# A change to a kernel

A Trainium2 kernel in raw Bass. Each change is traced through the code before it is run; then its result is given, and at the end why.

## The inputs

From the reference program:

~~~python
D_MODEL = 1024
BATCH = 1
SEQ = 512
DEPTH = 2
N_MIXERS = 2
N_RET_LAYERS = (DEPTH + 1) // 2
N_CONV_LAYERS = DEPTH // 2
RET_HEADS = 4
RET_DK = 256
RET_DV = 512
RET_QK = RET_HEADS * RET_DK
RET_V = RET_HEADS * RET_DV
RET_IN = 2 * RET_QK + 2 * RET_V
RET_CHUNK = 128
ROPE_BASE = 10000.0
CONV_WIDTH = 31
MOE_GROUPS = 4
MOE_EXPERTS_PER_GROUP = 8
MOE_EXPERTS = MOE_GROUPS * MOE_EXPERTS_PER_GROUP
MOE_TOPK = 2
MOE_FF = 512
MOE_BLOCK = 128
NORM_EPS = 1e-6
kernel_name = "hybrid_retention_conformer_hmoe"
_drawn_inputs = setup_inputs
def setup_inputs(seed: int = 0) -> dict:
    key = jax.random.key(seed)
    ks = iter(jax.random.split(key, 32))
    D = D_MODEL
    f32 = jnp.float32
    def nrm(shape, scale):
        return jax.random.normal(next(ks), shape, f32) * scale
    x = jax.random.normal(next(ks), (BATCH, SEQ, D), f32)
    offs = jax.random.randint(next(ks), (BATCH, 1), 0, 1024, dtype=jnp.int32)
    positions = (jnp.arange(SEQ, dtype=jnp.int32)[None, :] + offs).astype(jnp.int32)
    return {
        "x": x,
        "positions": positions,
        "norm_mix_g": 1.0 + nrm((DEPTH, D), 0.01),
        "norm_ffn_g": 1.0 + nrm((DEPTH, D), 0.01),
        "ret_w_in": nrm((N_RET_LAYERS, D, RET_IN), D ** -0.5),
        "ret_head_g": 1.0 + nrm((N_RET_LAYERS, RET_V), 0.01),
        "ret_w_out": nrm((N_RET_LAYERS, RET_V, D), RET_V ** -0.5),
        "conv_w_pw1": nrm((N_CONV_LAYERS, D, 2 * D), D ** -0.5),
        "conv_b_pw1": nrm((N_CONV_LAYERS, 2 * D), 0.01),
        "conv_w_dw": nrm((N_CONV_LAYERS, CONV_WIDTH, D), CONV_WIDTH ** -0.5),
        "conv_b_dw": nrm((N_CONV_LAYERS, D), 0.01),
        "conv_ln_g": 1.0 + nrm((N_CONV_LAYERS, D), 0.01),
        "conv_ln_b": nrm((N_CONV_LAYERS, D), 0.01),
        "conv_w_pw2": nrm((N_CONV_LAYERS, D, D), D ** -0.5),
        "conv_b_pw2": nrm((N_CONV_LAYERS, D), 0.01),
        "moe_w_rg": nrm((DEPTH, D, MOE_GROUPS), D ** -0.5),
        "moe_b_rg": nrm((DEPTH, MOE_GROUPS), 0.01),
        "moe_w_re": nrm((DEPTH, D, MOE_EXPERTS), D ** -0.5),
        "moe_b_re": nrm((DEPTH, MOE_EXPERTS), 0.01),
        "moe_w_gate": nrm((DEPTH, MOE_EXPERTS, D, MOE_FF), D ** -0.5),
        "moe_w_up": nrm((DEPTH, MOE_EXPERTS, D, MOE_FF), D ** -0.5),
        "moe_w_down": nrm((DEPTH, MOE_EXPERTS, MOE_FF, D), MOE_FF ** -0.5),
        "final_norm_g": 1.0 + nrm((D,), 0.01),
    }
def setup_inputs(seed=0):
    import zlib
    import numpy as np
    out = dict(_drawn_inputs(seed))
    spreads = {}
    factors = {'ret_head_g': 12.794,
     'conv_b_pw1': 3.908,
     'conv_b_dw': 3.539,
     'conv_ln_g': 33.315,
     'conv_ln_b': 32.31,
     'conv_b_pw2': 21.432,
     'moe_b_rg': 15.118,
     'final_norm_g': 32.057,
     'norm_ffn_g': 5.572,
     'moe_b_re': 4.593}
    for name, (base, spread) in spreads.items():
        noise = np.random.default_rng([zlib.crc32(name.encode()), seed]).standard_normal(out[name].shape)
        drawn = base * np.exp(spread * noise) if base else spread * noise
        out[name] = jnp.asarray(drawn.astype(out[name].dtype))
    for name, factor in factors.items():
        out[name] = (out[name] * factor).astype(out[name].dtype)
    return out
~~~

## The kernel

This version passes the check below. Parts that the changes do not touch are left out, as marked.

~~~python
from contextlib import ExitStack
import numpy as np
import concourse.bass as bass
from concourse import mybir
ALU = mybir.AluOpType
ACT = mybir.ActivationFunctionType
F32 = mybir.dt.float32
F32R = mybir.dt.float32r
I32 = mybir.dt.int32
U32 = mybir.dt.uint32
AX = mybir.AxisListType.X
P = 128
S = 512
D = 1024
NT = S // P
KT = D // P
HEADS, DK, DV = 4, 256, 512
QK, RV = HEADS * DK, HEADS * DV
WIDTH = 31
PAD = WIDTH - 1
NG, NPG = 4, 8
NE = NG * NPG
FF = 512
NL = 2
EPS = 1e-6
BLK = 32
QW = D // 4
GRP = 8
NBLK = 72
BIG = 1.0e6
FAR = 1.0e30
SLOT = 4096
NSLOT = 6
NWT = 4
TILES = 8
C_ID, C_TRI, C_ONE, C_IOTA, C_MOD = 0, 128, 256, 384, 456
C_INV, C_QOFF, C_REV4, C_REV32, C_A, C_TOK = 584, 585, 586, 590, 622, 630
NCONST = 638
G_MIX, G_FFN, G_HEAD, B_PW1, B_DW, LN_G, LN_B, W_DW = 0, 16, 32, 48, 64, 72, 80, 88
NPAR = W_DW + KT * WIDTH
SPARE = (NE - 3, NE - 2, NE - 1)
PE_CHANNELS = (2, 3)
DVE_CHANNELS = (0, 1, 4, 5, 6, 7)
SHARED, SHARED_TAPS = 7, 10
TWO_PI = 6.283185307179586
PI = 3.1415925
ROUND = 12582912.0
TURN = (6.28125, 0.0019350051879882812, 3.0199159819567e-07)
class Link:
    def __init__(self, eng, sem):
        self.eng, self.sem, self.n = eng, sem, 0
    def sent(self, ins):
        ins.then_inc(self.sem, 1)
        self.n = self.n + 1
    def wait(self):
        self.eng.wait_ge(self.sem, self.n)
    def done(self, ins):
        self.sent(ins)
        self.wait()
def program(nc, x_in, pos_in, const_in, decay_in, par_in, w_in, w_out, w_pw1, w_pw2, b_pw2,
            w_router, b_router, w_gate, w_up, w_down, g_final, out):
    with ExitStack() as ctx:
        def sb(name, shape, dt=F32):
            return ctx.enter_context(nc.sbuf_tensor(name, shape, dt))
        def sem(name):
            return ctx.enter_context(nc.semaphore(name))
        def sems(name, n):
            return [sem(f"{name}{i}") for i in range(n)]
        def next_tensor():
            return -(-nc.sbuf_base // 32) * 32
        ps = ctx.enter_context(nc.psum_tensor("ps", [P, 8, 512], F32))
# ... lines 72 to 75 left out
        hT = sb("hT", [P, KT, S])
        area_a_at = next_tensor()
        area_a = sb("area_a", [P, 4096])
        area_b = sb("area_b", [P, KT * (S + PAD)])
        area_c_at = next_tensor()
        area_c = sb("area_c", [P, 6144])
        trig = sb("trig", [P, 2, S])
        const = sb("const", [P, NCONST])
        par = sb("par", [P, NPAR])
        wr = sb("wr", [P, NL, KT, NG + NE])
        bias_2 = sb("bias_2", [1, D])
        bias_r = sb("bias_r", [P, NL, NG + NE])
        small = sb("small", [P, 64])
        cum = sb("cum", [P, NE + 2], I32)
        idx = sb("idx", [P, 2, NBLK], I32)
        idx_g = sb("idx_g", [P, GRP], I32)
        idx_s = sb("idx_s", [P, GRP], I32)
# ... lines 93 to 97 left out
        aT_e = sb("aT_e", [P, P])
        def over(name, shape, under, words):
            return nc.alloc_sbuf_tensor_at(name, shape, F32R, offset=under + 4 * words)
        hT_hi = over("hT_hi", [P, KT, S], hT_at, 0)
        w_hi = over("w_hi", [P, NWT, 512], ring_at, 4 * SLOT)
        w_lo = over("w_lo", [P, NWT, 512], ring_at, 4 * SLOT + NWT * 512)
        hT_lo = over("hT_lo", [P, KT, S], ring_at, 5 * SLOT)
        oT_hi = over("oT_hi", [P, NT, S], area_a_at, 2048)
        oT_lo = over("oT_lo", [P, NT, S], area_c_at, 2048)
        ident = const[:, C_ID:C_ID + P]
        tri = const[:, C_TRI:C_TRI + P]
        ones = const[:, C_ONE:C_ONE + P]
        eps = small[:, 0:1]
        ss = small[:, 4:8]
# ... lines 112 to 122 left out
        qT = area_c[:, 0:1024].rearrange("p (d s) -> p d s", d=2)
        kT = area_c[:, 1024:2048].rearrange("p (d s) -> p d s", d=2)
        tmp = area_c[:, 2048:4096].rearrange("p (d s) -> p d s", d=4)
        decay = area_c[:, 4096:6144].rearrange("p (h s) -> p h s", h=HEADS)
        z = area_c[:, 0:4096].rearrange("p (c s) -> p c s", c=KT)
        sig = area_c[:, 4096:5120].rearrange("p (b s) -> p b s", b=2)
        ln_root, ln_scale = sig[:, 0, :], sig[:, 1, :]
# ... lines 130 to 132 left out
        logits = area_b[:, 0:144].rearrange("p (i e) -> p i e", i=NT)
        le = area_b[:, 144:272].rearrange("p (i e) -> p i e", i=NT)
        eq = area_b[:, 272:400].rearrange("p (i e) -> p i e", i=NT)
        onehot = area_b[:, 400:656]
        before = area_b[:, 656:944]
        work = area_b[:, 944:1200].rearrange("p (j e) -> p j e", j=8)
        group_hot = area_b[:, 1200:1216].rearrange("p (i g) -> p i g", i=NT)
        pick, best, second, gate = (area_b[:, 1216 + 4 * n:1220 + 4 * n] for n in range(4))
        rank, base = area_b[:, 1232:1240], area_b[:, 1240:1248]
        ranki, blki = area_b[:, 1248:1256].bitcast(I32), area_b[:, 1256:1264].bitcast(I32)
        count, blocks, upto = area_b[:, 1264:1296].bitcast(I32), area_b[:, 1296:1328], area_b[:, 1328:1360]
        logitsT = area_b[0:NG + NE, 1408:1408 + S]
        spare = [hT[:, :, :].rearrange("p k s -> p (k s)"), area_c[:, 0:SLOT], area_b[:, 0:SLOT]]
        gfin = trig[:, :, :].rearrange("p a s -> p (a s)")
        slot_hot = area_c[:, 0:1024].rearrange("p (j s) -> p j s", j=8)
        block_hot = area_c[:, 1024:1024 + 16 * NBLK].rearrange("p (j b) -> p j b", j=8)
        hg_in = area_a[:, 0:GRP * QW].rearrange("p (b c) -> p b c", b=GRP)
        y_out = area_c[:, 4096:4096 + GRP * QW].rearrange("p (b c) -> p b c", b=GRP)
        xn_dram = [nc.dram_tensor(f"xn_dram{l}", [4 * S, QW], F32, kind="Internal").ap() for l in range(NL)]
        y_dram = [nc.dram_tensor(f"y_dram{l}", [8 * S, QW], F32, kind="Internal").ap() for l in range(NL)]
        slot_loaded = sems("slot_loaded", NSLOT)
        x_loaded = sems("x_loaded", NT)
        const_loaded = sem("const_loaded")
        decay_loaded = sem("decay_loaded")
        par_loaded = sem("par_loaded")
        pos_loaded = sem("pos_loaded")
# ... lines 159 to 165 left out
        pool_link = sem("pool_link")
# ... lines 167 to 171 left out
        hi_ready, lo_ready, tile_used = sem("hi_ready"), sem("lo_ready"), sem("tile_used")
        hThi_ready, hTlo_ready, oTlo_ready = sem("hThi_ready"), sem("hTlo_ready"), sem("oTlo_ready")
        combined = sem("combined")
        trig_arg = sem("trig_arg")
        trig_ready = sem("trig_ready")
        sc_mm, pv_mm, tr_mm = (sem(n) for n in ("sc_mm", "pv_mm", "tr_mm"))
        rot_ready, sT_ready, on_ready, x_added = (
# ... lines 179 to 188 left out
        def both(name):
            return sems(name, NL)
        wts_ready, rstd_ready, logitT_ready, logitT_mm, logit_mm, exp_arg, exp_ready, onehot_ready, rank_mm, cum_ready, spread_ready, idx_mm, idx_ready = (
            both(n) for n in ("wts_ready", "rstd_ready", "logitT_ready", "logitT_mm", "logit_mm", "exp_arg", "exp_ready", "onehot_ready", "rank_mm", "cum_ready",
                              "spread_ready", "idx_mm", "idx_ready"))
        gathered = [sems(f"gathered{l}_", GRP) for l in range(NL)]
# ... lines 195 to 201 left out
        def expert_base(l, s):
            early = sum(slots_of[e % 2][2] == s for e in SPARE)
            return after_ret[s] + l * (16 * (NE // 2 - early) + in_conv[s])
# ... lines 205 to 210 left out
        def tile_column(output, k):
            return (k % 4) * D + (k // 4) * 512 if output else k * 512
        block = ctx.enter_context(nc.Block())
        @block.sync
        def _(sp):
            def load_columns(s, w, k, lo, n, at=0):
                dst = ring[:, s, :].rearrange("p (k c) -> p k c", k=k)[:, :, at:at + n]
                sp.dma_start(dst, w[:, bass.ds(lo, n)].rearrange("(k p) c -> p k c", p=P)) \
                    .then_inc(slot_loaded[s], 16)
            def load_rows(s, w, lo, n):
                k = n // P
                dst = ring[:, s, :].rearrange("p (k c) -> p k c", k=k)
                sp.dma_start(dst, w[bass.ds(lo, n), :].rearrange("(k p) c -> p k c", p=P)) \
                    .then_inc(slot_loaded[s], 16)
            def load_head_qk(h):
                load_columns(0, w_in, KT, h * DK, DK)
                load_columns(0, w_in, KT, h * DK + QK, DK, at=DK)
            for i in range(NT):
                sp.dma_start(x[:, i, :], x_in[i * P:(i + 1) * P, :]).then_inc(x_loaded[i], 16)
            load_head_qk(0)
            load_columns(1, w_in, KT, 2 * QK, DV)
# ... lines 232 to 243 left out
            def first_experts(l, tiles):
                sources = [(w_gate, 0, D), (w_up, 0, D), (w_down, 0, FF), (w_gate, 1, D), (w_up, 1, D), (w_down, 1, FF)]
                for s, (w, e, n) in enumerate(sources):
                    if s < 4:
                        sp.wait_ge(lo_ready, tiles[s])
                    elif s == 4:
                        sp.wait_ge(tile_used, NWT + tiles[4])
                    load_rows(s, w[l, e], 0, n)
# ... lines 252 to 321 left out
        def _(pool):
            def split_lo(n, place, s, at):
                pool.wait_ge(hi_ready, n + 1)
                nc.gpsimd.tensor_tensor(w_lo[:, place, :], ring[:, s, at:at + 512],
                                        w_hi[:, place, :].bitcast(F32), ALU.subtract).then_inc(lo_ready, 1)
            with pool.Fori(0, HEADS) as h:
                for s in range(4):
                    for k in range(TILES):
                        split_lo(4 * TILES * h + (s * TILES + k), k % NWT, s, tile_column(s == 3, k))
            gather_bound, scatter_bound = pool.to_reg(4 * S - 1), pool.to_reg(8 * S - 1)
            for l in range(NL):
                def gather(b):
                    pool.indirect_dma_start(
                        hg_in[:, b, :], None, xn_dram[l],
                        bass.IndirectOffsetOnAxis(ap=idx_g[:, b:b + 1].bitcast(U32), axis=0),
                        bounds_check=gather_bound, oob_is_err=False).then_inc(gathered[l][b], 16)
                def scatter(b):
                    pool.indirect_dma_start(
                        y_dram[l], bass.IndirectOffsetOnAxis(ap=idx_s[:, b:b + 1].bitcast(U32), axis=0),
                        y_out[:, b, :], None, bounds_check=scatter_bound, oob_is_err=False) \
                        .then_inc((scattered_lo if b < GRP // 2 else scattered_hi)[l], 16)
                if l == 1:
                    for n in range(pw1_tiles + 2 * TILES):
# ... lines 345 to 349 left out
                pool.sem_inc(y_free[l], GRP)
                for b in range(GRP):
                    gather(b)
                    if b >= GRP // 2:
                        pool.wait_ge(gathered[l][b - GRP // 2], 16)
                        pool.sem_inc(rows_in[l], 1)
                total = pool.value_load(cum[0:1, NE:NE + 1], min_val=NE, max_val=NBLK - GRP)
                steps = pool.value_load(cum[0:1, NE + 1:NE + 2], min_val=NE // GRP - 1, max_val=NBLK // GRP - 2)
                for b in range(GRP):
                    pool.wait_ge(gathered[l][b], 16)
                with pool.Fori(0, steps) as g:
                    pool.tensor_copy(idx_g[:, :], idx[:, 1, bass.ds(GRP * g + GRP, GRP)]).then_inc(idx_copied[l], 1)
                    pool.tensor_copy(idx_s[:, :], idx[:, 0, bass.ds(GRP * g, GRP)]).then_inc(idx_copied[l], 1)
                    pool.wait_ge(idx_copied[l], 2 * g + 3)
                    for b in range(GRP):
                        ahead = (b + GRP // 2) % GRP
                        pool.wait_ge(gathered[l][ahead], 16 * g + (16 if ahead > b else 32))
                        pool.sem_inc(rows_in[l], 1)
                        pool.wait_ge(staged[l], GRP * g + (b + 1))
# ... lines 369 to 392 left out
        def _(act):
            link = Link(act, act_link)
            def norm_roots(n, x_ready):
                for i in range(NT):
                    x_ready(i)
                    link.done(nc.scalar.activation(xn[:, i, :], x[:, i, :], ACT.Square, accum_out=ss[:, i:i + 1]))
                    nc.scalar.activation(rt[:, i:i + 1], ss[:, i:i + 1], ACT.Sqrt, bias=eps,
                                         scale=1.0 / D).then_inc(root_ready, 1)
            def split_hi(n, place, s, at):
                act.wait_ge(tile_used, n + 1)
                nc.scalar.copy(w_hi[:, place, :], ring[:, s, at:at + 512]).then_inc(hi_ready, 1)
            def norm_hi(n, m, gain):
                for k in range(KT):
                    act.wait_ge(hT_mm, KT * n + k + 1)
                    nc.scalar.activation(hT_hi[:, k, :], ps[:, k, :], ACT.Copy,
                                         scale=par[:, gain + k:gain + k + 1]).then_inc(hThi_ready, 1)
            def turned_x(n):
                for k in range(0, KT, 2):
                    act.wait_ge(hT_mm, KT * n + k + 1)
                    nc.scalar.copy(hT[:, k, :], ps[:, k, :]).then_inc(hT_even, 1)
            def expert_norm(l):
                act.wait_ge(rstd_ready[l], 1)
                for i in range(NT):
                    nc.scalar.activation(xn[:, i, :], x[:, i, :], ACT.Copy, scale=rstd[:, i:i + 1]) \
                        .then_inc(xn_ready, 1)
# ... lines 418 to 432 left out
                        .then_inc(y_ready[l], 1)
                act.wait_ge(y_ready[l], total)
                act.sem_inc(y_ready[l], GRP)
            act.dma_start(const[:, :], const_in).then_inc(const_loaded, 16)
            act.dma_start(par[:, :], par_in).then_inc(par_loaded, 16)
            act.dma_start(area_b[:, 0:S].bitcast(I32), pos_in.partition_broadcast(P)).then_inc(pos_loaded, 16)
            act.dma_start(wr[:, :, :, :], w_router).then_inc(par_loaded, 16)
            act.dma_start(bias_2[:, :], b_pw2).then_inc(par_loaded, 16)
            act.dma_start(bias_r[:, :, :].rearrange("p l e -> p (l e)"), b_router.partition_broadcast(P)) \
                .then_inc(par_loaded, 16)
            act.wait_ge(pad_zero, 1)
            norm_roots(0, lambda i: act.wait_ge(x_loaded[i], 16))
            act.wait_ge(par_loaded, 64)
            norm_hi(0, 0, G_MIX)
            act.wait_ge(trig_arg, 1)
            nc.scalar.activation(trig[:, :, :], trig[:, :, :], ACT.Sin).then_inc(trig_ready, 1)
            with act.Fori(0, HEADS) as h:
                def split(s, first, last):
                    for k in range(first, last):
                        split_hi(4 * TILES * h + (s * TILES + k), k % NWT, s, tile_column(s == 3, k))
# ... lines 453 to 485 left out
            def split_conv(first, last):
                for n in range(first, last):
                    if n % TILES == 0:
                        s = n // TILES % 4
                        act.wait_ge(slot_loaded[s], expert_base(1, s) - in_conv[s] + (32 if n < pw1_tiles else 48))
                    split_hi(ret_tiles + n, n % NWT, n // TILES % 4, tile_column(False, n % TILES))
# ... lines 492 to 530 left out
        def _(pe):
            def turn_norm(n):
                for k in range(KT):
                    for i in range(NT):
                        if k == 0:
                            pe.wait_ge(xn_ready, 4 * n + i + 1)
                        last = nc.tensor.transpose(ps[:, k, i * P:(i + 1) * P], xn[:, i, k * P:(k + 1) * P], ident)
                    last.then_inc(hT_mm, 1)
            def turn_x(added, count):
                for k in range(KT):
                    for i in range(NT):
                        if k == 0:
                            pe.wait_ge(added, count - NT)
                        elif k == KT // 2:
                            pe.wait_ge(added, count - NT + i + 1)
                        last = nc.tensor.transpose(ps[:, k, i * P:(i + 1) * P], x[:, i, k * P:(k + 1) * P], ident)
                    last.then_inc(hT_mm, 1)
            def three(at, lhs, rhs, start, stop):
                nc.tensor.matmul(at, lhs[0], rhs[0], start=start, stop=False)
                nc.tensor.matmul(at, lhs[0], rhs[1], start=False, stop=False)
                return nc.tensor.matmul(at, lhs[1], rhs[0], start=False, stop=stop)
            def product(number, bank, weights_stand, operand=None, last=True, tiles=range(TILES), split=None):
                tokens = operand or (hT_hi, hT_lo)
                for k in tiles:
# ... lines 555 to 560 left out
                    for m in range(4):
# ... lines 562 to 566 left out
                        else:
                            ins = three(ps[:, bank + m, :], [t[:, row, cols] for t in tokens], w, start, stop)
                    ins.then_inc(tile_used, 1)
            def route(l):
                for k in range(KT):
                    pe.wait_ge(hT_odd if k % 2 else hT_even, 4 * l + k // 2 + 1)
                    last = nc.tensor.matmul(ps[0:NG + NE, 0, :], wr[:, l, k, :], hT[:, k, :],
                                            start=(k == 0), stop=(k == KT - 1))
                last.then_inc(logitT_mm[l], 1)
                pe.wait_ge(logitT_ready[l], 1)
                for i in range(NT):
                    last = nc.tensor.transpose(ps[:, 1, i * 64:i * 64 + NG + NE], logitsT[:, i * P:(i + 1) * P],
                                               ident[0:NG + NE, 0:NG + NE])
                last.then_inc(logit_mm[l], 1)
                pe.wait_ge(onehot_ready[l], 1)
                nc.tensor.matmul(ps[:, 5, 0:8 * NE], tri, onehot[:, :], start=True, stop=False)
                nc.tensor.matmul(ps[:, 5, 0:8 * NE], ones, before[:, 0:8 * NE], start=False, stop=True)
                nc.tensor.matmul(ps[:, 6, 0:NE], ones, before[:, 8 * NE:9 * NE], start=True, stop=True) \
                    .then_inc(rank_mm[l], 1)
                pe.wait_ge(spread_ready[l], 1)
                for j in range(8):
                    last = nc.tensor.matmul(ps[:, 7, 0:2 * NBLK], slot_hot[:, j, :], block_hot[:, j, :],
                                            start=(j == 0), stop=(j == 7))
                last.then_inc(idx_mm[l], 1)
            def turn_block(l, t):
                pe.wait_ge(staged[l], t + 1)
                for c in range(2):
                    last = nc.tensor.transpose(ps[:, 1, c * P:(c + 1) * P], hg[:, c * P:(c + 1) * P], ident)
                last.then_inc(t1_mm[l], 1)
            def one_block(l, t, pair, s_gate, s_up, s_down, early=None):
                gate_up = ring[:, s_gate:s_gate + 2, :].rearrange("p w (k f) -> p w k f", k=KT)
                down = (ring[:, s_down, :] if early is None else spare[early]).rearrange("p (k d) -> p k d", k=4)
# ... lines 599 to 639 left out
                def tile(s):
                    return lambda k: 4 * TILES * h + (s * TILES + k)
# ... lines 642 to 706 left out
        def _(dve):
            link = Link(dve, dve_link)
            V = nc.vector
            def scale_norm(n, tiles=range(NT)):
                for i in tiles:
                    dve.wait_ge(root_ready, 4 * n + i + 1)
                    link.done(V.reciprocal(rstd[:, i:i + 1], rt[:, i:i + 1]))
                    if n < 4:
                        V.tensor_scalar(xn[:, i, :], x[:, i, :], rstd[:, i:i + 1], None, ALU.mult) \
                            .then_inc(xn_ready, 1)
                    else:
                        V.scalar_tensor_tensor(out=xn[:, i, :], in0=x[:, i, :], scalar=rstd[:, i:i + 1],
                                               in1=gfin[:, :], op0=ALU.mult, op1=ALU.mult).then_inc(xn_ready, 1)
            def turned_x(n):
                for k in range(1, KT, 2):
                    dve.wait_ge(hT_mm, KT * n + k + 1)
                    V.tensor_copy(hT[:, k, :], ps[:, k, :]).then_inc(hT_odd, 1)
            def expert_norm(l, n):
                dve.wait_ge(root_ready, 4 * n + NT)
                V.reciprocal(rstd[:, :], rt[:, :]).then_inc(rstd_ready[l], 1)
            def norm_lo(n, m, gain):
                for k in range(KT):
                    dve.wait_ge(hThi_ready, KT * m + k + 1)
                    V.scalar_tensor_tensor(out=hT_lo[:, k, :], in0=ps[:, k, :], scalar=par[:, gain + k:gain + k + 1],
                                           in1=hT_hi[:, k, :].bitcast(F32), op0=ALU.mult, op1=ALU.subtract) \
                        .then_inc(hTlo_ready, 1)
            def first_max(l, scores, best, rev, n, oh):
                shape = [P, NT, n]
                link.done(V.tensor_tensor(eq[:, :, 0:n], scores, best.unsqueeze(2).to_broadcast(shape), ALU.is_equal))
                link.done(V.tensor_tensor(eq[:, :, 0:n], eq[:, :, 0:n], rev.unsqueeze(1).to_broadcast(shape), ALU.mult))
                link.done(V.tensor_reduce(pick[:, :], eq[:, :, 0:n], AX, ALU.max))
                link.done(V.tensor_tensor(oh, eq[:, :, 0:n], pick[:, :].unsqueeze(2).to_broadcast(shape), ALU.is_equal))
            def route(l):
                dve.wait_ge(logitT_mm[l], 1)
                V.tensor_copy(logitsT, ps[0:NG + NE, 0, :]).then_inc(logitT_ready[l], 1)
                dve.wait_ge(logit_mm[l], 1)
                dve.wait_ge(rstd_ready[l], 1)
                for i in range(NT):
                    link.sent(V.scalar_tensor_tensor(out=logits[:, i, :], in0=ps[:, 1, i * 64:i * 64 + NG + NE],
                                                     scalar=rstd[:, i:i + 1], in1=bias_r[:, l, :],
                                                     op0=ALU.mult, op1=ALU.add))
                link.wait()
                lg = logits[:, :, 0:NG]
                link.done(V.tensor_reduce(best[:, :], lg, AX, ALU.max))
# ... lines 751 to 755 left out
                for i in range(NT):
                    link.sent(V.tensor_tensor(
                        le[:, i, :].rearrange("p (g e) -> p g e", g=NG),
                        logits[:, i, NG:NG + NE].rearrange("p (g e) -> p g e", g=NG),
                        group_hot[:, i, :].unsqueeze(2).to_broadcast([P, NG, NPG]), ALU.add))
                link.wait()
                rev = const[:, C_REV32:C_REV32 + NE]
                oh = onehot[:, :].rearrange("p (j e) -> p j e", j=8)
                link.done(V.tensor_reduce(best[:, :], le[:, :, :], AX, ALU.max))
                first_max(l, le[:, :, :], best[:, :], rev, NE, oh[:, 0:NT, :])
                link.done(V.scalar_tensor_tensor(out=le[:, :, :], in0=oh[:, 0:NT, :], scalar=-3.0 * FAR,
                                                 in1=le[:, :, :], op0=ALU.mult, op1=ALU.add))
                link.done(V.tensor_reduce(second[:, :], le[:, :, :], AX, ALU.max))
                V.tensor_tensor(expert_exp, second[:, :], best[:, :], ALU.subtract).then_inc(exp_arg[l], 1)
                first_max(l, le[:, :, :], second[:, :], rev, NE, oh[:, NT:2 * NT, :])
                link.done(V.memset(before[:, 0:NE], 0.0))
                for j in range(8):
                    ins = V.tensor_tensor(before[:, (j + 1) * NE:(j + 2) * NE], before[:, j * NE:(j + 1) * NE],
                                          onehot[:, j * NE:(j + 1) * NE], ALU.add)
                    if j < 7:
                        link.done(ins)
                ins.then_inc(onehot_ready[l], 1)
                dve.wait_ge(rank_mm[l], 1)
                link.done(V.tensor_scalar(count[:, :], ps[:, 6, 0:NE], BLK - 1.0, None, ALU.add))
                link.done(V.tensor_single_scalar(count[:, :], count[:, :], 5, ALU.arith_shift_right))
                link.done(V.tensor_scalar(blocks[:, :], count[:, :], 1.0, None, ALU.max))
                link.done(V.tensor_tensor_scan(upto[:, :], blocks[:, :], blocks[:, :], 0.0, ALU.add, ALU.bypass))
# ... lines 783 to 794 left out
                link.done(V.tensor_single_scalar(ranki[:, :], ranki[:, :], BLK - 1, ALU.bitwise_and))
                link.done(V.tensor_copy(rank[:, :], ranki[:, :]))
                link.done(V.tensor_tensor(base[:, :], base[:, :], blki[:, :], ALU.add))
                link.sent(V.tensor_tensor(slot_hot[:, :, :],
                                          const[:, C_MOD:C_MOD + P].unsqueeze(1).to_broadcast([P, 8, P]),
                                          rank[:, :].unsqueeze(2).to_broadcast([P, 8, P]), ALU.is_equal))
                link.done(V.tensor_tensor(block_hot[:, :, 0:NBLK],
                                          const[:, C_IOTA:C_IOTA + NBLK].unsqueeze(1).to_broadcast([P, 8, NBLK]),
                                          base[:, :].unsqueeze(2).to_broadcast([P, 8, NBLK]), ALU.is_equal))
                link.done(V.tensor_tensor(block_hot[:, :, NBLK:2 * NBLK], block_hot[:, :, 0:NBLK],
                                          const[:, C_TOK:C_TOK + 8].unsqueeze(2).to_broadcast([P, 8, NBLK]), ALU.mult))
                V.tensor_tensor(block_hot[:, :, 0:NBLK], block_hot[:, :, 0:NBLK],
                                const[:, C_A:C_A + 8].unsqueeze(2).to_broadcast([P, 8, NBLK]), ALU.mult) \
                    .then_inc(spread_ready[l], 1)
                dve.wait_ge(idx_mm[l], 1)
                dve.wait_ge(spread_ready[l], 1)
                table = before[:, 0:2 * NBLK]
                link.done(V.tensor_scalar(table, ps[:, 7, 0:2 * NBLK], 0.0, BIG, ALU.is_equal, ALU.mult))
                link.done(V.tensor_tensor(table, table, ps[:, 7, 0:2 * NBLK], ALU.add))
                V.tensor_scalar(idx[:, :, :], table.rearrange("p (a b) -> p a b", a=2), 4.0, const[:, C_QOFF:C_QOFF + 1],
                                ALU.mult, ALU.add).then_inc(idx_ready[l], 1)
                dve.wait_ge(exp_ready[l], 2)
                link.done(V.tensor_reduce(gate[:, :], group_exp.rearrange("p (i g) -> p i g", i=NT), AX, ALU.add))
# ... lines 818 to 822 left out
            def turned_block(l, t, gain):
                for c in range(2):
                    ins = V.tensor_tensor(
                        hgT[:, :, :].rearrange("p (q c) s -> p c q s", c=2)[:, c],
                        ps[:, 1, c * P:(c + 1) * P].rearrange("p (q s) -> p q s", q=4),
                        par[:, gain:gain + KT].rearrange("p (q c) -> p c q", c=2)[:, c].unsqueeze(2)
                        .to_broadcast([P, 4, BLK]), ALU.mult)
                ins.then_inc(hgT_ready[l], 1)
            def stage(l, t):
                dve.wait_ge(rows_in[l], t + 1)
                V.tensor_copy(hg[:, :], area_a[:, bass.ds((t % GRP) * QW, QW)]).then_inc(staged[l], 1)
# ... lines 834 to 849 left out
            def combine(l, n):
                dve.wait_ge(wts_ready[l], 1)
                for i in range(NT):
                    dve.wait_ge(y_loaded[l][i], 16)
                    for k in range(2):
# ... lines 855 to 857 left out
                        if k == 0:
                            link.done(ins)
                    ins.then_inc(combined, 1)
                    if i > 0:
                        scale_norm(n, [i - 1])
                scale_norm(n, [NT - 1])
            V.memset(small[:, 0:4], EPS).then_inc(pad_zero, 1)
            link.done(V.memset(cum[:, 0:1], 0))
            dve.wait_ge(const_loaded, 16)
            dve.wait_ge(pos_loaded, 16)
            ang, turns, low, wrap = (tmp[:, n, :] for n in range(4))
            sin, cos = trig[:, 0, :], trig[:, 1, :]
            link.done(V.tensor_copy(ang, area_b[:, 0:S].bitcast(I32)))
            link.done(V.tensor_scalar(ang, ang, const[:, C_INV:C_INV + 1], None, ALU.mult))
            link.done(V.tensor_scalar(turns, ang, 1.0 / TWO_PI, ROUND, ALU.mult, ALU.add))
            link.done(V.tensor_scalar(turns, turns, ROUND, None, ALU.subtract))
            for part in TURN:
                link.done(V.scalar_tensor_tensor(out=ang, in0=turns, scalar=-part, in1=ang, op0=ALU.mult, op1=ALU.add))
            link.done(V.tensor_scalar(low, ang, TWO_PI / 4, None, ALU.add))
            link.done(V.tensor_scalar(wrap, low, PI, -TWO_PI, ALU.is_gt, ALU.mult))
            link.done(V.tensor_tensor(low, low, wrap, ALU.add))
            link.done(V.tensor_scalar(sin, ang, PI, -PI, ALU.min, ALU.max))
            V.tensor_scalar(cos, low, PI, -PI, ALU.min, ALU.max).then_inc(trig_arg, 1)
            scale_norm(0)
            dve.wait_ge(par_loaded, 64)
            norm_lo(0, 0, G_MIX)
            V.sem_inc(x_added, 8)
            for l in range(NL):
                gains = par[:, G_FFN + KT * l:G_FFN + KT * (l + 1)].unsqueeze(2).to_broadcast([P, KT, NG + NE])
                link.done(V.tensor_tensor(wr[:, l], wr[:, l], gains, ALU.mult))
            dve.wait_ge(trig_ready, 1)
            dve.wait_ge(decay_loaded, 16)
            with dve.Fori(0, HEADS) as h:
                for n, dst in enumerate((qT, kT)):
# ... lines 892 to 898 left out
                    V.tensor_tensor(tmp[:, 2, :], lo, sin, ALU.mult)
                    V.tensor_tensor(tmp[:, 3, :], hi, cos, ALU.mult).then_inc(dve_head, 1)
                    dve.wait_ge(dve_head, 2 * h + (n + 1))
                    V.tensor_tensor(dst[:, 0, :], tmp[:, 0, :], tmp[:, 1, :], ALU.subtract).then_inc(rot_ready, 1)
# ... lines 903 to 935 left out
            def glu(j):
                for c in (2 * j, 2 * j + 1):
                    dve.wait_ge(sig_ready, c + 1)
                    V.scalar_tensor_tensor(out=uT[:, c, PAD:PAD + S], in0=ps[:, 4 * (j % 2) + c % 2, :],
                                           scalar=par[:, B_PW1 + c:B_PW1 + c + 1], in1=sig[:, c % 2, :],
                                           op0=ALU.add, op1=ALU.mult).then_inc(u_ready, 1)
# ... lines 942 to 980 left out
            def scale_z(k):
                V.tensor_tensor(z[:, k, :], z[:, k, :], ln_scale, ALU.mult).then_inc(zn_ready, 1)
# ... lines 983 to 1001 left out
_NAMES = ("x_in", "pos_in", "const_in", "decay_in", "par_in", "w_in", "w_out", "w_pw1", "w_pw2", "b_pw2",
# ... lines 1003 to 1024 left out
def kernel(**inputs):
# ... lines 1026 to 1028 left out
    const, decay = shape_constants()
    def columns(w):
        return w.reshape(-1, P).T
# ... lines 1032 to 1046 left out
    aps = [nc.dram_tensor(n, arrays[n].shape, mybir.dt.from_np(arrays[n].dtype), kind="ExternalInput").ap()
           for n in _NAMES]
    out = nc.dram_tensor("out", (S, D), F32, kind="ExternalOutput").ap()
# ... lines 1050 to 1053 left out
~~~

## The check

Each version is built for the chip and then run in the instruction-level simulator with its race detector on. The run must end, and the outputs must be finite and agree with the reference within bounds. A version can fail by a data race, a semaphore race, a deadlock, NaN or inf, wrong values, a read of memory that it has not written, or a refusal by the build. The simulator fills memory that was never written with NaN and refuses most reads of bytes that still belong to an earlier tile.

## Change 1, to the kernel above

~~~diff
--- before.py
+++ after.py
@@ -76,6 +76,7 @@
         hT = sb("hT", [P, KT, S])
         area_a_at = next_tensor()
         area_a = sb("area_a", [P, 4096])
+        area_b_at = next_tensor()
         area_b = sb("area_b", [P, KT * (S + PAD)])
         area_c_at = next_tensor()
         area_c = sb("area_c", [P, 6144])
@@ -86,6 +87,7 @@
         bias_2 = sb("bias_2", [1, D])
         bias_r = sb("bias_r", [P, NL, NG + NE])
         small = sb("small", [P, 64])
+        counting = sb("counting", [P, 2, P], F32R)
         cum = sb("cum", [P, NE + 2], I32)
         idx = sb("idx", [P, 2, NBLK], I32)
         idx_g = sb("idx_g", [P, GRP], I32)
@@ -104,8 +106,10 @@
         hT_lo = over("hT_lo", [P, KT, S], ring_at, 5 * SLOT)
         oT_hi = over("oT_hi", [P, NT, S], area_a_at, 2048)
         oT_lo = over("oT_lo", [P, NT, S], area_c_at, 2048)
+        onehot_r = over("onehot_r", [P, (NT * 2 + 1) * NE], area_b_at, 400)
+        slot_hot_r = over("slot_hot_r", [P, 8, P], area_c_at, 0)
+        block_hot_r = over("block_hot_r", [P, 8, 2 * NBLK], area_c_at, 8 * P)
         ident = const[:, C_ID:C_ID + P]
-        tri = const[:, C_TRI:C_TRI + P]
         ones = const[:, C_ONE:C_ONE + P]
         eps = small[:, 0:1]
         ss = small[:, 4:8]
@@ -123,6 +127,8 @@
         qT = area_c[:, 0:1024].rearrange("p (d s) -> p d s", d=2)
         kT = area_c[:, 1024:2048].rearrange("p (d s) -> p d s", d=2)
         tmp = area_c[:, 2048:4096].rearrange("p (d s) -> p d s", d=4)
+        ang, turns, low, wrap = (tmp[:, n, :] for n in range(4))
+        sin, cos = trig[:, 0, :], trig[:, 1, :]
         decay = area_c[:, 4096:6144].rearrange("p (h s) -> p h s", h=HEADS)
         z = area_c[:, 0:4096].rearrange("p (c s) -> p c s", c=KT)
         sig = area_c[:, 4096:5120].rearrange("p (b s) -> p b s", b=2)
@@ -134,7 +140,7 @@
         le = area_b[:, 144:272].rearrange("p (i e) -> p i e", i=NT)
         eq = area_b[:, 272:400].rearrange("p (i e) -> p i e", i=NT)
         onehot = area_b[:, 400:656]
-        before = area_b[:, 656:944]
+        table = area_b[:, 688:688 + 2 * NBLK]
         work = area_b[:, 944:1200].rearrange("p (j e) -> p j e", j=8)
         group_hot = area_b[:, 1200:1216].rearrange("p (i g) -> p i g", i=NT)
         pick, best, second, gate = (area_b[:, 1216 + 4 * n:1220 + 4 * n] for n in range(4))
@@ -144,8 +150,7 @@
         logitsT = area_b[0:NG + NE, 1408:1408 + S]
         spare = [hT[:, :, :].rearrange("p k s -> p (k s)"), area_c[:, 0:SLOT], area_b[:, 0:SLOT]]
         gfin = trig[:, :, :].rearrange("p a s -> p (a s)")
-        slot_hot = area_c[:, 0:1024].rearrange("p (j s) -> p j s", j=8)
-        block_hot = area_c[:, 1024:1024 + 16 * NBLK].rearrange("p (j b) -> p j b", j=8)
+        block_hot = area_c[:, 3328:3328 + 8 * NBLK].rearrange("p (j b) -> p j b", j=8)
         hg_in = area_a[:, 0:GRP * QW].rearrange("p (b c) -> p b c", b=GRP)
         y_out = area_c[:, 4096:4096 + GRP * QW].rearrange("p (b c) -> p b c", b=GRP)
         xn_dram = [nc.dram_tensor(f"xn_dram{l}", [4 * S, QW], F32, kind="Internal").ap() for l in range(NL)]
@@ -172,6 +177,7 @@
         hi_ready, lo_ready, tile_used = sem("hi_ready"), sem("lo_ready"), sem("tile_used")
         hThi_ready, hTlo_ready, oTlo_ready = sem("hThi_ready"), sem("hTlo_ready"), sem("oTlo_ready")
         combined = sem("combined")
+        angle_ready = sem("angle_ready")
         trig_arg = sem("trig_arg")
         trig_ready = sem("trig_ready")
         sc_mm, pv_mm, tr_mm = (sem(n) for n in ("sc_mm", "pv_mm", "tr_mm"))
@@ -225,6 +231,8 @@
             def load_head_qk(h):
                 load_columns(0, w_in, KT, h * DK, DK)
                 load_columns(0, w_in, KT, h * DK + QK, DK, at=DK)
+            sp.dma_start(area_b[:, 0:S].bitcast(I32), pos_in.partition_broadcast(P)).then_inc(pos_loaded, 16)
+            sp.dma_start(const[:, :], const_in).then_inc(const_loaded, 16)
             for i in range(NT):
                 sp.dma_start(x[:, i, :], x_in[i * P:(i + 1) * P, :]).then_inc(x_loaded[i], 16)
             load_head_qk(0)
@@ -324,6 +332,13 @@
                 pool.wait_ge(hi_ready, n + 1)
                 nc.gpsimd.tensor_tensor(w_lo[:, place, :], ring[:, s, at:at + 512],
                                         w_hi[:, place, :].bitcast(F32), ALU.subtract).then_inc(lo_ready, 1)
+            link = Link(pool, pool_link)
+            pool.wait_ge(angle_ready, 1)
+            link.done(nc.gpsimd.tensor_scalar(low, ang, TWO_PI / 4, None, ALU.add))
+            link.done(nc.gpsimd.tensor_scalar(wrap, low, PI, -TWO_PI, ALU.is_gt, ALU.mult))
+            link.done(nc.gpsimd.tensor_tensor(low, low, wrap, ALU.add))
+            nc.gpsimd.tensor_scalar(sin, ang, PI, -PI, ALU.min, ALU.max).then_inc(trig_arg, 1)
+            nc.gpsimd.tensor_scalar(cos, low, PI, -PI, ALU.min, ALU.max).then_inc(trig_arg, 1)
             with pool.Fori(0, HEADS) as h:
                 for s in range(4):
                     for k in range(TILES):
@@ -350,8 +365,8 @@
                 pool.sem_inc(y_free[l], GRP)
                 for b in range(GRP):
                     gather(b)
-                    if b >= GRP // 2:
-                        pool.wait_ge(gathered[l][b - GRP // 2], 16)
+                    if 2 <= b < GRP // 2 + 2:
+                        pool.wait_ge(gathered[l][b - 2], 16)
                         pool.sem_inc(rows_in[l], 1)
                 total = pool.value_load(cum[0:1, NE:NE + 1], min_val=NE, max_val=NBLK - GRP)
                 steps = pool.value_load(cum[0:1, NE + 1:NE + 2], min_val=NE // GRP - 1, max_val=NBLK // GRP - 2)
@@ -433,9 +448,7 @@
                         .then_inc(y_ready[l], 1)
                 act.wait_ge(y_ready[l], total)
                 act.sem_inc(y_ready[l], GRP)
-            act.dma_start(const[:, :], const_in).then_inc(const_loaded, 16)
             act.dma_start(par[:, :], par_in).then_inc(par_loaded, 16)
-            act.dma_start(area_b[:, 0:S].bitcast(I32), pos_in.partition_broadcast(P)).then_inc(pos_loaded, 16)
             act.dma_start(wr[:, :, :, :], w_router).then_inc(par_loaded, 16)
             act.dma_start(bias_2[:, :], b_pw2).then_inc(par_loaded, 16)
             act.dma_start(bias_r[:, :, :].rearrange("p l e -> p (l e)"), b_router.partition_broadcast(P)) \
@@ -444,7 +457,7 @@
             norm_roots(0, lambda i: act.wait_ge(x_loaded[i], 16))
             act.wait_ge(par_loaded, 64)
             norm_hi(0, 0, G_MIX)
-            act.wait_ge(trig_arg, 1)
+            act.wait_ge(trig_arg, 2)
             nc.scalar.activation(trig[:, :, :], trig[:, :, :], ACT.Sin).then_inc(trig_ready, 1)
             with act.Fori(0, HEADS) as h:
                 def split(s, first, last):
@@ -579,13 +592,16 @@
                                                ident[0:NG + NE, 0:NG + NE])
                 last.then_inc(logit_mm[l], 1)
                 pe.wait_ge(onehot_ready[l], 1)
-                nc.tensor.matmul(ps[:, 5, 0:8 * NE], tri, onehot[:, :], start=True, stop=False)
-                nc.tensor.matmul(ps[:, 5, 0:8 * NE], ones, before[:, 0:8 * NE], start=False, stop=True)
-                nc.tensor.matmul(ps[:, 6, 0:NE], ones, before[:, 8 * NE:9 * NE], start=True, stop=True) \
-                    .then_inc(rank_mm[l], 1)
+                nc.tensor.matmul(ps[:, 5, 0:9 * NE], counting[:, 0, :], onehot_r[:, :], start=True, stop=False)
+                for j in range(8):
+                    last = nc.tensor.matmul(
+                        ps[:, 5, (j + 1) * NE:9 * NE].rearrange("p (r e) -> p r e", e=NE), counting[:, 1, :],
+                        onehot_r[:, j * NE:(j + 1) * NE].unsqueeze(1).to_broadcast([P, 8 - j, NE]),
+                        start=False, stop=(j == 7))
+                last.then_inc(rank_mm[l], 1)
                 pe.wait_ge(spread_ready[l], 1)
                 for j in range(8):
-                    last = nc.tensor.matmul(ps[:, 7, 0:2 * NBLK], slot_hot[:, j, :], block_hot[:, j, :],
+                    last = nc.tensor.matmul(ps[:, 7, 0:2 * NBLK], slot_hot_r[:, j, :], block_hot_r[:, j, :],
                                             start=(j == 0), stop=(j == 7))
                 last.then_inc(idx_mm[l], 1)
             def turn_block(l, t):
@@ -730,12 +746,16 @@
                     V.scalar_tensor_tensor(out=hT_lo[:, k, :], in0=ps[:, k, :], scalar=par[:, gain + k:gain + k + 1],
                                            in1=hT_hi[:, k, :].bitcast(F32), op0=ALU.mult, op1=ALU.subtract) \
                         .then_inc(hTlo_ready, 1)
-            def first_max(l, scores, best, rev, n, oh):
+            def first_max(l, scores, best, rev, n, oh, ready=None):
                 shape = [P, NT, n]
                 link.done(V.tensor_tensor(eq[:, :, 0:n], scores, best.unsqueeze(2).to_broadcast(shape), ALU.is_equal))
                 link.done(V.tensor_tensor(eq[:, :, 0:n], eq[:, :, 0:n], rev.unsqueeze(1).to_broadcast(shape), ALU.mult))
                 link.done(V.tensor_reduce(pick[:, :], eq[:, :, 0:n], AX, ALU.max))
-                link.done(V.tensor_tensor(oh, eq[:, :, 0:n], pick[:, :].unsqueeze(2).to_broadcast(shape), ALU.is_equal))
+                ins = V.tensor_tensor(oh, eq[:, :, 0:n], pick[:, :].unsqueeze(2).to_broadcast(shape), ALU.is_equal)
+                if ready is None:
+                    link.done(ins)
+                else:
+                    ins.then_inc(ready, 1)
             def route(l):
                 dve.wait_ge(logitT_mm[l], 1)
                 V.tensor_copy(logitsT, ps[0:NG + NE, 0, :]).then_inc(logitT_ready[l], 1)
@@ -761,22 +781,17 @@
                 link.wait()
                 rev = const[:, C_REV32:C_REV32 + NE]
                 oh = onehot[:, :].rearrange("p (j e) -> p j e", j=8)
+                oh_r = onehot_r[:, 0:8 * NE].rearrange("p (j e) -> p j e", j=8)
+                link.sent(V.tensor_scalar(onehot_r[:, 8 * NE:9 * NE], const[:, C_ONE:C_ONE + NE], 0.0, None, ALU.mult))
                 link.done(V.tensor_reduce(best[:, :], le[:, :, :], AX, ALU.max))
-                first_max(l, le[:, :, :], best[:, :], rev, NE, oh[:, 0:NT, :])
+                first_max(l, le[:, :, :], best[:, :], rev, NE, oh_r[:, 0:NT, :])
                 link.done(V.scalar_tensor_tensor(out=le[:, :, :], in0=oh[:, 0:NT, :], scalar=-3.0 * FAR,
                                                  in1=le[:, :, :], op0=ALU.mult, op1=ALU.add))
                 link.done(V.tensor_reduce(second[:, :], le[:, :, :], AX, ALU.max))
                 V.tensor_tensor(expert_exp, second[:, :], best[:, :], ALU.subtract).then_inc(exp_arg[l], 1)
-                first_max(l, le[:, :, :], second[:, :], rev, NE, oh[:, NT:2 * NT, :])
-                link.done(V.memset(before[:, 0:NE], 0.0))
-                for j in range(8):
-                    ins = V.tensor_tensor(before[:, (j + 1) * NE:(j + 2) * NE], before[:, j * NE:(j + 1) * NE],
-                                          onehot[:, j * NE:(j + 1) * NE], ALU.add)
-                    if j < 7:
-                        link.done(ins)
-                ins.then_inc(onehot_ready[l], 1)
+                first_max(l, le[:, :, :], second[:, :], rev, NE, oh_r[:, NT:2 * NT, :], onehot_ready[l])
                 dve.wait_ge(rank_mm[l], 1)
-                link.done(V.tensor_scalar(count[:, :], ps[:, 6, 0:NE], BLK - 1.0, None, ALU.add))
+                link.done(V.tensor_scalar(count[:, :], ps[:, 5, 8 * NE:9 * NE], BLK - 1.0, None, ALU.add))
                 link.done(V.tensor_single_scalar(count[:, :], count[:, :], 5, ALU.arith_shift_right))
                 link.done(V.tensor_scalar(blocks[:, :], count[:, :], 1.0, None, ALU.max))
                 link.done(V.tensor_tensor_scan(upto[:, :], blocks[:, :], blocks[:, :], 0.0, ALU.add, ALU.bypass))
@@ -795,20 +810,20 @@
                 link.done(V.tensor_single_scalar(ranki[:, :], ranki[:, :], BLK - 1, ALU.bitwise_and))
                 link.done(V.tensor_copy(rank[:, :], ranki[:, :]))
                 link.done(V.tensor_tensor(base[:, :], base[:, :], blki[:, :], ALU.add))
-                link.sent(V.tensor_tensor(slot_hot[:, :, :],
+                link.sent(V.tensor_tensor(slot_hot_r[:, :, :],
                                           const[:, C_MOD:C_MOD + P].unsqueeze(1).to_broadcast([P, 8, P]),
                                           rank[:, :].unsqueeze(2).to_broadcast([P, 8, P]), ALU.is_equal))
-                link.done(V.tensor_tensor(block_hot[:, :, 0:NBLK],
+                link.done(V.tensor_tensor(block_hot[:, :, :],
                                           const[:, C_IOTA:C_IOTA + NBLK].unsqueeze(1).to_broadcast([P, 8, NBLK]),
                                           base[:, :].unsqueeze(2).to_broadcast([P, 8, NBLK]), ALU.is_equal))
-                link.done(V.tensor_tensor(block_hot[:, :, NBLK:2 * NBLK], block_hot[:, :, 0:NBLK],
+                link.sent(V.tensor_tensor(block_hot_r[:, :, NBLK:2 * NBLK], block_hot[:, :, :],
                                           const[:, C_TOK:C_TOK + 8].unsqueeze(2).to_broadcast([P, 8, NBLK]), ALU.mult))
-                V.tensor_tensor(block_hot[:, :, 0:NBLK], block_hot[:, :, 0:NBLK],
+                V.tensor_tensor(block_hot_r[:, :, 0:NBLK], block_hot[:, :, :],
                                 const[:, C_A:C_A + 8].unsqueeze(2).to_broadcast([P, 8, NBLK]), ALU.mult) \
                     .then_inc(spread_ready[l], 1)
+                link.wait()
                 dve.wait_ge(idx_mm[l], 1)
                 dve.wait_ge(spread_ready[l], 1)
-                table = before[:, 0:2 * NBLK]
                 link.done(V.tensor_scalar(table, ps[:, 7, 0:2 * NBLK], 0.0, BIG, ALU.is_equal, ALU.mult))
                 link.done(V.tensor_tensor(table, table, ps[:, 7, 0:2 * NBLK], ALU.add))
                 V.tensor_scalar(idx[:, :, :], table.rearrange("p (a b) -> p a b", a=2), 4.0, const[:, C_QOFF:C_QOFF + 1],
@@ -865,23 +880,21 @@
             link.done(V.memset(cum[:, 0:1], 0))
             dve.wait_ge(const_loaded, 16)
             dve.wait_ge(pos_loaded, 16)
-            ang, turns, low, wrap = (tmp[:, n, :] for n in range(4))
-            sin, cos = trig[:, 0, :], trig[:, 1, :]
             link.done(V.tensor_copy(ang, area_b[:, 0:S].bitcast(I32)))
             link.done(V.tensor_scalar(ang, ang, const[:, C_INV:C_INV + 1], None, ALU.mult))
             link.done(V.tensor_scalar(turns, ang, 1.0 / TWO_PI, ROUND, ALU.mult, ALU.add))
             link.done(V.tensor_scalar(turns, turns, ROUND, None, ALU.subtract))
-            for part in TURN:
-                link.done(V.scalar_tensor_tensor(out=ang, in0=turns, scalar=-part, in1=ang, op0=ALU.mult, op1=ALU.add))
-            link.done(V.tensor_scalar(low, ang, TWO_PI / 4, None, ALU.add))
-            link.done(V.tensor_scalar(wrap, low, PI, -TWO_PI, ALU.is_gt, ALU.mult))
-            link.done(V.tensor_tensor(low, low, wrap, ALU.add))
-            link.done(V.tensor_scalar(sin, ang, PI, -PI, ALU.min, ALU.max))
-            V.tensor_scalar(cos, low, PI, -PI, ALU.min, ALU.max).then_inc(trig_arg, 1)
+            for n, part in enumerate(TURN):
+                ins = V.scalar_tensor_tensor(out=ang, in0=turns, scalar=-part, in1=ang, op0=ALU.mult, op1=ALU.add)
+                if n < 2:
+                    link.done(ins)
+            ins.then_inc(angle_ready, 1)
             scale_norm(0)
             dve.wait_ge(par_loaded, 64)
             norm_lo(0, 0, G_MIX)
             V.sem_inc(x_added, 8)
+            for n, at in enumerate((C_TRI, C_ONE)):
+                link.sent(V.tensor_copy(counting[:, n, :], const[:, at:at + P]))
             for l in range(NL):
                 gains = par[:, G_FFN + KT * l:G_FFN + KT * (l + 1)].unsqueeze(2).to_broadcast([P, KT, NG + NE])
                 link.done(V.tensor_tensor(wr[:, l], wr[:, l], gains, ALU.mult))
~~~

### Trace

1. Hunks in order.
- `area_b_at`: address label before `area_b`.
- `counting` [P,2,128] F32R: 1 KiB more per partition; the total cannot be formed, `ring` and `x` being left out.
- New F32R aliases: `onehot_r` on area_b words 400..688, `slot_hot_r` on area_c 0..1024, `block_hot_r` on area_c 1024..2176; `tri` removed.
- `ang, turns, low, wrap`, `sin, cos` moved to the outer scope.
- `before` removed; `table` = area_b 688..832.
- `block_hot` moved to area_c 3328..3904.
- New semaphore `angle_ready`.
- `pos` and `const` DMAs move from ACT to SP.
- Pool gains five trig ops, a `Link` on `pool_link`, two increments of `trig_arg`.
- Pool gather loop: condition of the `rows_in` increments.
- ACT waits `trig_arg` ≥ 2.
- PE route: nine F32R matmuls into bank 5, columns 0..288; bank 6 unused; index matmuls read the `_r` aliases.
- `first_max` gains `ready`.
- DVE route: zeroes `onehot_r[256:288]`, writes one-hots through `oh_r`, count from `ps[:, 5, 256:288]`.
- DVE writes `slot_hot_r`, `block_hot`, `block_hot_r`; extra `link.wait()`.
- DVE prologue: `angle_ready`, copies into `counting`.

2. Moved DMAs. DVE keeps `dve.wait_ge(const_loaded, 16)` and `pos_loaded`; each has one increment. PE reads `ident` after `xn_ready`, which DVE raises in `scale_norm(0)`, after that wait. Closed.

3. Trig chain. DVE: parts n = 0, 1 are linked, n = 2 raises `angle_ready`. Pool waits for it, links `low`, `wrap`, `low`, then writes `sin` and `cos`, `trig_arg` 0→2; ACT's wait for 2 needs both. Does DVE overwrite `tmp` while Pool reads it? The rotary writes follow `dve.wait_ge(trig_ready, 1)`, which follows both increments. The operands are SBUF fp32, legal on Pool.

4. `pool_link` existed before; the new Link raises it to 3. No printed line uses it otherwise; lines 345..349 and 369..392 are left out.

5. Gather loop. Before: b = 4..7 waited on `gathered` 0..3. After: b = 2..5 wait on `gathered[b-2]` = 0..3. Four increments, in the same order; b = 2 waits on gather 0, already issued. `stage` t waits `rows_in` ≥ t+1 and reads slot t % 8: t = 0 needs gather 0, t = 3 gather 3. The later loop waits all eight before `idx_g` is rewritten. The pairing holds.

6. Bank 5 values. The first matmul, `start=True`, writes tri.T @ `onehot_r` over columns 0..288 (≤ 512), block 8 being zeros, so every column has its bit set. j = 0 adds column sums of block 0 to blocks 1..8 (8 repeats, columns 32..288); j = 3 to blocks 4..8; j = 7 to block 8 only. Block j ends as tri part plus sums of blocks before j, as `ones @ before` gave; block 8 is the total that bank 6 held. One group, one `first_mm`. `stop` comes only on j = 7; the Trainium skill's "PSUM — Partial Sum Buffer" states that `last_mm` has no observable effect. The broadcast is a step-0 middle dimension of the moving operand with a contiguous output; its partitions come from dim 0. Matmuls complete in program order, so `rank_mm` on the last covers all nine. Values 0/1 and token numbers up to 512 are small integers; the precision of float32r the Trainium skill does not say.

7. Writers under each new name. `counting`: two DVE copies with `link.sent`, followed by `link.done` on `wr`, whose wait counts all sent; `onehot_ready` comes much later. `onehot_r[256:288]`: `link.sent`, covered by the next `link.done`. `oh_r[0:4]`: linked in `first_max`; the next op reads the same bytes as `oh[:, 0:NT]` through `area_b`. Old lines already read `w_hi` only under its own name, so how the simulator treats a read of bytes written under an alias is not shown; the order itself is closed by the link. `table` 688..832 lies clear of `onehot_r` (ends 688) and `work` (starts 944). Bank 5 has one reader, DVE, after `rank_mm`.

8. Second `first_max`. Its last instruction, `ins = V.tensor_tensor(oh, eq, pick, is_equal)`, now takes `ins.then_inc(ready, 1)` with no link. It writes words 528..656 and reads `eq`, `pick`. Does a later DVE instruction touch these without a wait? The next line is `dve.wait_ge(rank_mm[l], 1)`; `rank_mm` follows PE's `pe.wait_ge(onehot_ready[l], 1)`, which follows `ins`. So every later DVE read of `onehot` is ordered through PE. Does `onehot_ready` also cover the earlier writes? Those were waited on by DVE before `ins` issued. The removed block took with it only links on `before`. Its neighbour `expert_exp` stays unlinked, and reads only `second`, `best`; the first op of `first_max` writes `eq`, no overlap.

9. Spread. `slot_hot_r` is sent, `block_hot` is `link.done`, which waits both. Then `block_hot_r[:, :, 72:144]` is `link.sent` on `dve_link`, and `block_hot_r[:, :, 0:72]` raises `spread_ready`. `link.wait()` comes after that increment is issued. PE does `pe.wait_ge(spread_ready[l], 1)` and reads `block_hot_r[:, j, 0:144]`, both halves. Is the write of the upper half ordered before PE's read? PE never waits on `dve_link`. In the old code this write was `link.done`, so DVE held the `spread_ready` instruction until it completed. Now the only tie is queue order of two DVE instructions.

10. Testing that tie. "PSUM — Partial Sum Buffer" states the VectorE queue is strict FIFO and that an attached increment fires on completion of its own instruction. "VectorE: DVE Perf Modes" warns that with no semaphore the next op can start early and a reader sees the writer's tail stale; that concerns a read at the start of the next op, not the completion of it. Both instructions write 576 elements through the same write path. The passing code holds the same shape in `turned_block`: c = 0 writes half of `hgT` with no semaphore, c = 1 raises `hgT_ready`, and the consumer lies in the left-out `one_block`; likewise `tmp[:, 2, :]` unlinked before `dve_head`. That supports, but does not prove, that a later DVE completion covers an earlier write; the Trainium skill does not say it for VectorE. The suspicion stays open.

11. Regions. `block_hot` 3328..3904 and `block_hot_r` up to 2176 are disjoint, and overlap `tmp`, `oT_lo` (2048..4096) and `z`, used in the mixer phases. Route begins after `logitT_mm`, behind PE's earlier matmuls, so PE reads of `oT_lo` are complete. All lie within `spare[1]` 0..4096; its load is left out, and the old `block_hot` lay inside it too. DVE's reads of `block_hot` finish before `link.wait()` and `spread_ready`, both waited before `idx_ready`. `y_out` starts at 4096, clear.

12. Weighing. No fault is certain on the printed lines. First among possible ones is the race of step 9, then a build refusal of the F32R broadcast operand, then an alias read of step 7. The riskiest new access is PE's read of `block_hot_r[:, j, 72:144]`; the line standing for it is `pe.wait_ge(spread_ready[l], 1)`, raised by the instruction behind the writer in DVE's FIFO. Counts and values agree, so the forecast is a narrow pass.

Verdict before the run: it passes the check (chance of passing: 57 in 100).

### Result

The version read memory that it had not written, or went out of bounds.

~~~text
RuntimeError: Attempt to read data for sbuf tensor area_b (id: 10) accessed memory that's potentially conflicting with
  - onehot_r_55 (line 102, 
~~~

## Trying a fix

Step 7 raised this alias read: the cut message names `area_b` as reader, `onehot_r_55` as conflict; 55 and 102 belong to `onehot_r`. The printed read is `oh[:, 0:NT, :]`. Redefining `onehot` as a bitcast of `onehot_r` covers it and, likely, left-out uses.

~~~diff
--- before.py
+++ after.py
@@ -140,5 +140,5 @@
         le = area_b[:, 144:272].rearrange("p (i e) -> p i e", i=NT)
         eq = area_b[:, 272:400].rearrange("p (i e) -> p i e", i=NT)
-        onehot = area_b[:, 400:656]
+        onehot = onehot_r[:, 0:8 * NE].bitcast(F32)
         table = area_b[:, 688:688 + 2 * NBLK]
         work = area_b[:, 944:1200].rearrange("p (j e) -> p j e", j=8)
~~~

`onehot` keeps its 256 words and F32 type, but now belongs to the tensor that wrote them, as `w_hi[:, place, :].bitcast(F32)` already does. No space, count or wait changes. `block_hot` is written and read through `area_c`, and the index matmuls read their writers' names. Hidden risks remain: the partial-width accumulation with its late `stop` in bank 5, the broadcast F32R operand, and the unlinked upper half of `block_hot_r`. A pass is more likely than not. Chance of passing: 77 in 100.

The patched version passed the check.

The pass confirms that a read of the one-hots through `onehot_r` is accepted; the version was not run on a chip. The patch only quiets the check: addresses, values, waits and instruction order stay as they were. It gives up no overlap and no part of the change. That left-out lines read `onehot` too was a guess that the run does not settle. The printed code shows no other place to mend.

## Why change 1 failed

The rule comes from the message and the check's description: the simulator refuses most reads under one tensor's name of bytes that another tensor holds. Before the change `first_max` wrote through `oh` itself, so writer and reader shared `area_b`. The `link.done` ordered this read before and after the change. By the code, only the checker objects; on a chip this is not run.

The trace in hindsight. Step 7 reached the faulty read and let it go: "how the simulator treats a read of bytes written under an alias is not shown; the order itself is closed by the link." It settled the ordering and left ownership by name open, although the check states that most reads of bytes that still belong to an earlier tile are refused. The step had part of the evidence in `w_hi`: printed fp32 reads of aliases use the alias's own name, as in `w_hi[:, place, :].bitcast(F32)` and `hT_hi[:, k, :].bitcast(F32)`. Step 8 likewise asked only about order, as for the later DVE reads of `onehot`.

Step 12 ranked this read last, though it occurs on every schedule. Its first-ranked suspicion, PE's read of `block_hot_r[:, j, 72:144]` behind `spread_ready`, and the broadcast F32R operand both stand unchanged in the patched version. The build and race detector accept them, so neither is a fault under this check; how the chip behaves on them was not tried. Step 6's "token numbers up to 512" covers only the `C_TOK` half of `block_hot_r`. The `C_A` half feeds the scatter index, and `8 * S` rows at four rows per entry imply values up to about 1024; the constants themselves are left out.

To carry over. When a change moves a write to a new alias allocated over an existing SBUF tensor, list every remaining read that takes the data of that write and check that each goes through the alias, by `bitcast` if the type differs. Reads under the old name of words since written again under that name are not meant. A semaphore that orders the read does not satisfy the simulator's check of which tensor holds the bytes.
